# A change to a kernel

A Trainium2 kernel in Tile. Each change is traced through the code before it is run; then its result is given, and at the end why.

## The inputs

From the reference program:

~~~python
D_MODEL = 4096
BATCH = 1
SEQ = 256
DEPTH = 1
MIX_WIDTH = D_MODEL
ML_HEADS = 8
ML_DV = MIX_WIDTH // 2 // ML_HEADS
ML_DQK = ML_DV // 2
ML_WIDTH = ML_HEADS * ML_DV
ML_QK_WIDTH = ML_HEADS * ML_DQK
ML_CHUNK = 64
ML_CONV = 4
NSA_HEADS = 16
NSA_HD = (MIX_WIDTH - ML_WIDTH) // NSA_HEADS
NSA_GROUPS = 4
NSA_HPG = NSA_HEADS // NSA_GROUPS
NSA_WIDTH = NSA_HEADS * NSA_HD
NSA_KV_WIDTH = NSA_GROUPS * NSA_HD
CMP_STRIDE = 16
CMP_LEN = 2 * CMP_STRIDE
CMP_HIDDEN = 2 * NSA_HD
SEL_LEN = 64
SEL_TOPK = 16
SEL_QBLOCK = 64
WIN = 512
WIN_QBLOCK = 128
N_BRANCH = 3
REL_BUCKETS = 32
REL_MAX_DIST = 128
PLE_DIM = 256
EPS = 1e-6
NEG_INF = -1e30
FORCE_SCORE = 1e4
IN_SPLITS = (ML_QK_WIDTH, ML_QK_WIDTH, ML_WIDTH, ML_WIDTH, ML_WIDTH, ML_HEADS, ML_HEADS,
             NSA_WIDTH, NSA_KV_WIDTH, NSA_KV_WIDTH, NSA_KV_WIDTH, NSA_KV_WIDTH,
             NSA_KV_WIDTH, NSA_KV_WIDTH, NSA_HEADS * N_BRANCH, NSA_WIDTH)
IN_WIDTH = sum(IN_SPLITS)
_drawn_inputs = setup_inputs
def setup_inputs(seed: int = 0) -> dict:
    key = jax.random.key(seed)
    ks = jax.random.split(key, 20)
    L = DEPTH
    def nrm(k, shape, s):
        return s * jax.random.normal(k, shape, jnp.float32)
    return {
        'x': nrm(ks[0], (BATCH, SEQ, D_MODEL), 1.0),
        'p': nrm(ks[1], (DEPTH, BATCH, SEQ, PLE_DIM), 1.0),
        'norm_w': 1.0 + nrm(ks[2], (L, D_MODEL), 0.05),
        'w_in': nrm(ks[3], (L, D_MODEL, IN_WIDTH), D_MODEL ** -0.5),
        'ml_conv_w': nrm(ks[4], (L, ML_CONV, 2 * ML_QK_WIDTH), ML_CONV ** -0.5),
        'ml_i_bias': nrm(ks[5], (L, ML_HEADS), 0.1),
        'ml_f_bias': 3.0 + nrm(ks[6], (L, ML_HEADS), 0.5),
        'ml_head_norm_w': 1.0 + nrm(ks[7], (L, ML_HEADS, ML_DV), 0.05),
        'nsa_q_norm_w': 1.0 + nrm(ks[8], (L, NSA_HD), 0.05),
        'nsa_k_norm_w': 1.0 + nrm(ks[9], (L, N_BRANCH, NSA_HD), 0.05),
        'cmp_pe_k': nrm(ks[10], (L, CMP_LEN, NSA_HD), 0.1),
        'cmp_pe_v': nrm(ks[11], (L, CMP_LEN, NSA_HD), 0.1),
        'cmp_k_w1': nrm(ks[12], (L, CMP_LEN * NSA_HD, CMP_HIDDEN), (CMP_LEN * NSA_HD) ** -0.5),
        'cmp_k_w2': nrm(ks[13], (L, CMP_HIDDEN, NSA_HD), CMP_HIDDEN ** -0.5),
        'cmp_v_w1': nrm(ks[14], (L, CMP_LEN * NSA_HD, CMP_HIDDEN), (CMP_LEN * NSA_HD) ** -0.5),
        'cmp_v_w2': nrm(ks[15], (L, CMP_HIDDEN, NSA_HD), CMP_HIDDEN ** -0.5),
        'rel_bias': nrm(ks[16], (REL_BUCKETS, NSA_HEADS), 0.5),
        'w_out': nrm(ks[17], (L, MIX_WIDTH, D_MODEL), MIX_WIDTH ** -0.5),
        'ple_proj': nrm(ks[18], (L, PLE_DIM, D_MODEL), PLE_DIM ** -0.5),
        'ple_gate': nrm(ks[19], (L, D_MODEL, D_MODEL), D_MODEL ** -0.5),
    }
def setup_inputs(seed=0):
    import zlib
    import numpy as np
    out = dict(_drawn_inputs(seed))
    spreads = {}
    factors = {'ml_i_bias': 64.0,
     'ml_head_norm_w': 5.669,
     'nsa_q_norm_w': 8.0,
     'nsa_k_norm_w': 8.0,
     'cmp_pe_k': 8.0,
     'cmp_pe_v': 5.381,
     'rel_bias': 6.063}
    for name, (base, spread) in spreads.items():
        noise = np.random.default_rng([zlib.crc32(name.encode()), seed]).standard_normal(out[name].shape)
        drawn = base * np.exp(spread * noise) if base else spread * noise
        out[name] = __import__('jax').numpy.asarray(drawn.astype(out[name].dtype))
    for name, factor in factors.items():
        out[name] = (out[name] * factor).astype(out[name].dtype)
    return out
~~~

## The kernel

This version passes the check below. Parts that the changes do not touch are left out, as marked.

~~~python
from collections import deque
from contextlib import ExitStack
import numpy as np
import concourse.bass as bass
import concourse.tile as tile
from concourse import mybir
from concourse._compat import with_exitstack
from concourse.masks import make_identity
F32 = mybir.dt.float32
F32R = mybir.dt.float32r
AF = mybir.ActivationFunctionType
OP = mybir.AluOpType
AX = mybir.AxisListType
S = 256
D = 4096
EPS = 1e-6
NEG = -1e30
NCMP = 15
HD = 128
COLS = {"kc": 10256, "vc": 10768, "ks": 11280, "vs": 11792, "kw": 12304, "vw": 12816}
COLS.update({f"nq{i}": 8208 + 512 * i for i in range(4)})
COLS.update({f"mq{i}": 512 * i for i in range(2)})
COLS.update({f"mk{i}": 1024 + 512 * i for i in range(2)})
COLS.update({f"mv{i}": 2048 + 512 * i for i in range(4)})
GATES = [("nz", 0), ("nz", 1), ("mz", 0), ("mo", 0), ("mz", 1), ("mo", 1)]
GATE0 = {"nz": 13376, "mz": 6144, "mo": 4096}
PAIRS = [("kc", "vc"), ("ks", "kw"), ("vs", "vw"), ("mv0", "mv1"), ("mv2", "mv3")]
SINGLES = ["nq0", "nq1", "nq2", "nq3", "mq0", "mk0", "mq1", "mk1"]
P1, P2, P3, P4, P5 = range(-11, -6)
LOOK = 3
RAWB = 6
MIXED = (3, 5, 7, 9, 11, 13)
MORE = 1
def _plan(head, mixed, between, tail):
    p = [("C", k) for k in head]
    for m, k in zip(mixed, between):
        ms = m if isinstance(m, tuple) else (m,)
        p += [("a", x) for x in ms] + [("C", k)] + [("c", x) for x in ms]
    return p + [("C", k) for k in tail]
PROJ = [("p", 0), ("p", 1)]
# ... lines 41 to 52 stand in the diff
    "x": {9: ("sq", None), 11: ("pt", None), 3: ("qt", None), 5: ("qt", None), 1: ("b", 0)},
    "y": {3: ("qt", None), 5: ("qt", None), 7: ("sq", None), 13: ("pt", None), 9: ("b", 0), 11: ("b", 1), 1: ("a", 0)},
}
HOMES["r"] = HOMES["y"]
PLANS[-1] = PLANS[3] = SHIFT
PLANS[0] = _plan((0, 1, 2, 3, 4, 5, 6, 7), (9, 11, 13), (8, 10, 12), (14, 15))
PLANS[4] = PLANS[0][:8] + PROJ + PLANS[0][8:]
PLANS.update({g: _plan((0,), (), (), ()) + PROJ + _plan((1,), MIXED, (2, 4, 6, 8, 10, 12), (14, 15)) for g in (5, 6, 7)})
class Acc:
    def __init__(self, n):
        self.n, self.i, self.t = n, 0, None
@with_exitstack
def hymba_block(ctx: ExitStack, tc: tile.TileContext, a, out: bass.AP):
    nc = tc.nc
    MM = nc.tensor.matmul
    cp = ctx.enter_context(tc.tile_pool(name="consts", bufs=1))
    sm_ = ctx.enter_context(tc.tile_pool(name="smalls", bufs=1))
    wk = ctx.enter_context(tc.tile_pool(name="work", bufs=1))
    psp = ctx.enter_context(tc.tile_pool(name="psum", bufs=1, space=bass.MemoryType.PSUM))
    drp = ctx.enter_context(tc.tile_pool(name="dram", bufs=1, space=bass.MemoryType.DRAM))
    ctx.enter_context(tc.manual_schedule())
    def bank(bset, i, shape):
        if bset:
            return side(i, shape)
        return psp.tile(shape, F32, tag=f"mm{i // 2}", name=f"mm{i // 2}", bufs=2)
    def side(i, shape):
        return psp.tile(shape, F32, tag=f"sd{i}", name=f"sd{i}")
    def utile(shape):
        return wk.tile(shape, F32, tag="u", name="u", bufs=3)
    def sqtile(shape):
        return wk.tile(shape, F32, tag="sq", name="sq")
    def stile(shape):
        return wk.tile(shape, F32, tag="s", name="s", bufs=3)
    def pttile(shape):
        return wk.tile(shape, F32, tag="pt", name="pt", bufs=2)
    def small(shape, tag, bufs=2):
        return sm_.tile(shape, F32, tag=tag, name=tag, bufs=bufs)
    def const(name, shape):
        t = cp.tile(shape, F32, name=name + "_c")
        nc.gpsimd.dma_start(t, a[name])
        return t
    sm_.tile([128, 16], F32, name="pad")
    nw = cp.tile([128, 32], F32, name="nw")
    nc.scalar.dma_start(nw, a["nw"])
    warm = utile([128, 512])
    nc.vector.memset(warm, 0.0)
    nc.scalar.activation(warm[:, 0:1], warm[:, 1:2], AF.Copy)
    wps = side(3, [128, 512])
    for _ in range(3):
        MM(wps, warm[:, 128:256], warm, start=True, stop=True)
    idn = cp.tile([128, 128], F32, name="idn")
# ... lines 104 to 122 left out
    rt = cp.tile([128, 2], F32, name="rt")
# ... lines 124 to 128 left out
    kct = cp.tile([128, 4, NCMP], F32, name="kct")
    vcmp = wk.tile([128, 4, 128], F32, tag="vcmp", name="vcmp")
    mrow = cp.tile([8, 256], F32, name="mrow")
    gt = cp.tile([128, 3, 8], F32, name="gt")
    em = cp.tile([128, 2, 8], F32, name="em")
    hss = cp.tile([128, 2, 8], F32, name="hss")
    rr = cp.tile([128, 2, 8], F32, name="rr")
    mrow_d = drp.tile([8, 256], F32, name="mrow_d")
    rext_d = drp.tile([16, 384], F32, name="rext_d")
    fifo, urgent, dry = deque(), deque(), []
    shut = [None]
    behind = deque()
    done = set()
    def step(queues=None):
        for queue in queues or (urgent, fifo):
            while queue:
                try:
                    next(queue[0])
                    return True
                except StopIteration:
                    queue.popleft()
        return False
    def step_dry():
        for g in list(dry):
            got = next(g, g)
            if got is g:
                dry.remove(g)
            elif got == "wait":
                continue
            return True
        return False
    def require(flag):
        n = 0
        while flag not in done:
            n += 1
            assert (step() or step_dry()) and n < 10000, flag
    def rsqrt(dst, src, n):
        nc.scalar.activation(dst, src, AF.Sqrt, scale=1.0 / n, bias=epst[0:dst.shape[0]])
        nc.vector.reciprocal(dst, dst)
    def scaled(dst, ps, t, eng):
        if eng:
            nc.scalar.activation(dst, ps, AF.Copy, scale=rt[:, t:t + 1])
        else:
            nc.vector.tensor_scalar(dst, ps, rt[:, t:t + 1], None, op0=OP.mult)
    nat = [None] * 4
    def t_rms():
        ssq = small([128, 2, 4], "ssq")
        def load(j):
            nat[j] = wk.tile([128, 2, 1024], F32, tag=f"nat{j % 2}", name=f"xn{j}")
            nc.sync.dma_start(nat[j], a["x"][:, j * 1024:(j + 1) * 1024].rearrange("(t p) c -> p t c", p=128))
        while "x15" not in done:
            yield "wait"
        load(0)
        yield "wait"
        yield "wait"
        load(1)
        for j in range(4):
            for _ in range(3):
                yield "wait"
            for t in range(2):
                nc.scalar.activation(nat[j][:, t], nat[j][:, t], AF.Square, accum_out=ssq[:, t, j:j + 1])
                yield
            if j < 2:
                load(j + 2)
        ss = small([128, 2], "ss")
        nc.vector.tensor_reduce(ss, ssq, axis=AX.X, op=OP.add)
        yield
        rsqrt(rt, ss, D)
        nc.vector.tensor_scalar(cw, knw, qnw[:, 0:1], HD ** -0.5, op0=OP.mult, op1=OP.mult)
        done.add("rt")
        yield
    def t_onehot():
        held["oh"] = wk.tile([33, 864], F32, tag="sq", name="oh")
        nc.gpsimd.dma_start(held["oh"], a["onehot"])
        yield
    def t_tables():
        oh = held.pop("oh")
        p0 = side(0, [16, 384])
        MM(p0, rel33, oh[:, 0:384], start=True, stop=True)
        p1 = side(1, [128, 15, 16])
        for c in range(15):
            i0 = 384 + 128 - 16 * c - 31 + 255
            MM(p1[:, c, :], oh[:, i0:i0 + 128], rel33, start=True, stop=True)
            if c % 5 == 4:
                yield
        rext = stile([16, 384])
        nc.vector.tensor_copy(rext, p0)
        nc.gpsimd.dma_start(rext_d, rext)
        nc.vector.tensor_copy(biasc[:, 0:15], p1)
        yield
    def evac_u(ps, flag):
        u = utile([128, 2, 512])
        scaled(u[:, 0], ps[0], 0, True)
        scaled(u[:, 1], ps[1], 1, False)
        done.add(flag)
        return u
    def transposed(u, t):
        p = side(t, [128, 4, 128])
        for i in range(4):
            nc.tensor.transpose(p[:, i, :], u[:, t, i * 128:(i + 1) * 128], idn)
        return p
    held = {}
    def t_c2(us):
        for kv in range(2):
            u = us[1 - kv]
            ct = wk.tile([128, 4, 256], F32, tag="qt", name="ct", bufs=2)
            held[f"c{kv}"] = ct
            pp = [transposed(u, 0), transposed(u, 1)]
            yield
            nc.scalar.activation(ct[:, :, 0:128], pp[0], AF.Copy)
            nc.vector.tensor_copy(ct[:, :, 128:256], pp[1])
            yield
        done.add("ct")
    xq = [None] * 4
    def t_xp():
        while "ct" not in done:
            yield "wait"
# ... lines 246 to 266 left out
    def t_small_a():
# ... lines 268 to 276 left out
        dry.append(t_onehot())
        yield
    def t_small_b():
# ... lines 280 to 315 left out
        nc.scalar.activation(em, p[:, 3:5, :], AF.Exp, scale=-1.0)
        yield
    def normed(u):
# ... lines 319 to 325 left out
        nc.scalar.activation(ss, ss, AF.Sqrt, scale=1.0 / HD, bias=epst)
# ... lines 327 to 330 left out
    def t_kk(us):
# ... lines 332 to 338 left out
        def root(br):
            nc.scalar.activation(ss[br], ss[br], AF.Sqrt, scale=1.0 / HD, bias=epst)
# ... lines 341 to 344 left out
        def keep(br, pp):
            kh, kl = held["kh"], held["kl"]
            c = cw[:, br + 1:br + 2]
            for t in range(2):
                r = slice(t * 128, (t + 1) * 128)
                nc.scalar.activation(kh[:, :, br, r], pp[t], AF.Copy, scale=c)
# ... lines 351 to 382 left out
    def t_cmp_b():
# ... lines 384 to 416 left out
        nc.scalar.activation(kn, pk, AF.Copy, scale=ss[0:60, 0:1])
# ... lines 418 to 424 left out
    def t_evac(ps, flag):
        held[flag] = evac_u(ps, flag)
        unread.append(flag)
        yield
    def t_nq(flag, g):
# ... lines 430 to 508 left out
        def bias_max(i):
            h, t = units[i]
            n = 128 * (t + 1)
            sb[i] = stile([128, 2, n])
            nc.vector.tensor_tensor(sb[i], psd[i], tb.pop(i)[:, n - 1::-1][:, None, :].to_broadcast([128, 2, n]), op=OP.add)
            mx[i] = small([128, 2], "mx2", 3)
            nc.vector.tensor_reduce(mx[i], sb[i], axis=AX.X, op=OP.max, negate=True)
        def expo(i):
            sums[i] = small([128, 2], "sm2", 3)
            for b in range(2):
                nc.scalar.activation(sb[i][:, b], sb[i][:, b], AF.Exp, bias=mx[i][:, b:b + 1],
                                     accum_out=sums[i][:, b:b + 1])
        def coef(i):
            h, t = units[i]
            nc.vector.reciprocal(sums[i], sums[i])
            nc.vector.tensor_mul(sums[i], sums[i], sg4[:, t, 4 * g + h, 1:3])
        def scale(i):
            for b in range(2):
                nc.scalar.activation(sb[i][:, b], sb[i][:, b], AF.Copy, scale=sums[i][:, b:b + 1])
        def trans(i):
            h, t = units[i]
            psd[i] = side(1, [128, 2, t + 1, 128])
            for b in range(2):
                for s in range(t + 1):
                    nc.tensor.transpose(psd[i][:, b, s, :], sb[i][:, b, s * 128:(s + 1) * 128], idn)
        def copy_pt(i):
            h, t = units[i]
            ptb[i] = pttile([128, 2, t + 1, 128])
            nc.vector.tensor_copy(ptb[i], psd[i])
        def pv(i):
            h, t = units[i]
            if h == 0:
                o[t] = side(2 + t, [128, 4, 128])
            for b in range(2):
                for s in range(t + 1):
                    MM(o[t][:, h, :], ptb[i][:, b, s, :], v[:, s, b, g * 128:(g + 1) * 128],
                       start=(h == 0 and b == 0 and s == 0), stop=False)
            if h == 3:
                MM(o[t].rearrange("p h d -> p (h d)"), cm["pct"][:, t, :], cm["bd"].rearrange("p h d -> p (h d)"),
                   start=False, stop=True)
        def out_t(t):
            nc.scalar.activation(y[:, t, (g % 2) * 512:(g % 2) * 512 + 512], o[t].rearrange("p h d -> p (h d)"), AF.Copy)
        def at(f, i):
            if 0 <= i < 8:
                f(i)
        branch = compressed()
        for i in range(11):
            at(scores, i)
            at(trans, i - 2)
            next(branch, None)
            at(pv, i - 3)
# ... lines 560 to 568 stand in the diff
                y = nat[2 + g // 2]
                out_t(0)
            if i == 10:
                out_t(1)
                done.add(f"nq{g}")
            yield
    def t_mqk(flag, k, j):
        u = held.pop(flag)
        pp = [transposed(u, 0), transposed(u, 1)]
        unread.remove(flag)
        c = utile([128, 4, 264])
        nc.gpsimd.memset(c[:, :, 0:3], 0.0)
        yield
        nc.scalar.activation(c[:, :, 3:131], pp[0], AF.Copy)
        nc.vector.tensor_copy(c[:, :, 131:259], pp[1])
        yield
        acc = sqtile([128, 4, 256])
        for h in range(4):
            w = cwt[:, 8 * k + 4 * j + h]
            nc.vector.tensor_scalar(acc[:, h], c[:, h, 0:256], w[:, 0:1], None, op0=OP.mult)
            for i in range(1, 4):
                nc.vector.scalar_tensor_tensor(acc[:, h], c[:, h, i:i + 256], w[:, i:i + 1], acc[:, h],
                                               op0=OP.mult, op1=OP.add)
            yield
        r = wk.tile([128, 4, 256], F32, tag="qt", name="mqk", bufs=2)
        nc.scalar.activation(r, acc, AF.Silu)
        held[f"m{k}"] = r
        yield
    def t_mlstm(j):
        q, k, v = held["m0"], held["m1"], held[f"mv{j}"]
        mbs = {}
        def load_m(hl):
            mbs[hl] = wk.tile([128, 2, 128], F32, tag="tb", name="mb", bufs=3)
            nc.gpsimd.dma_start(mbs[hl], bass.AP(tensor=mrow_d.tensor, offset=mrow_d.offset + (4 * j + hl) * 256,
                                                 ap=[[0, 128], [1, 256]]))
        for hl in range(2):
            load_m(hl)
        y = nat[j] = wk.tile([128, 2, 1024], F32, tag=f"nat{j}", name=f"y{j}")
        yield
        st = [{} for _ in range(4)]
        def scores(hl):
            ps = st[hl]["ps"] = side(hl % 2, [128, 3, 128])
            MM(ps[:, 0:2, :].rearrange("p a b -> p (a b)"), k[:, hl, 0:128], q[:, hl, :], start=True, stop=True)
            MM(ps[:, 2, :], k[:, hl, 128:256], q[:, hl, 128:256], start=True, stop=True)
        def decay(hl):
            h, mb = 4 * j + hl, mbs.pop(hl)
            if hl + 2 < 4:
                load_m(hl + 2)
            w = st[hl]["w"] = stile([128, 3, 128])
            tm = st[hl]["tm"] = stile([128, 2, 128])
            nc.vector.tensor_tensor(tm, mb, future[:, None, :].to_broadcast([128, 2, 128]), op=OP.add)
            nc.scalar.activation(w[:, 1], mb[:, 1], AF.Exp, bias=gt[:, 1, h:h + 1], scale=-1.0)
        def decay2(hl):
            h, w, tm = 4 * j + hl, st[hl]["w"], st[hl]["tm"]
            nc.scalar.activation(w[:, 0], tm[:, 0], AF.Exp, bias=gt[:, 0, h:h + 1], scale=-1.0)
            nc.scalar.activation(w[:, 2], tm[:, 1], AF.Exp, bias=gt[:, 2, h:h + 1], scale=-1.0)
# ... lines 625 to 633 left out
        def normal(hl):
# ... lines 635 to 643 left out
            for t in range(2):
                nc.scalar.activation(jk[:, t], n[t][:, 0:256], AF.Square, scale=dn[:, t:t + 1],
                                     accum_out=hss[:, t, h:h + 1])
                nc.scalar.activation(y[:, t, hl * 256:hl * 256 + 256], n[t][:, 0:256], AF.Copy, scale=dn[:, t:t + 1])
# ... lines 648 to 662 left out
    def mixed_tiles(kp, which):
        tag, i = HOMES[which][kp]
        if tag == "pt":
            return [wk.tile([128, 4, 128], F32R, tag="pt", name="cb", bufs=2) for _ in range(2)]
# ... lines 667 to 673 left out
    def t_mix(kps, flag, after=None, gap=0):
        f = {}
        while after and after not in done:
            yield "wait"
        for i in range(len(kps) + 1):
            if i:
                nc.vector.tensor_sub(cb[flag, kps[i - 1]][1], f[i - 1], cb[flag, kps[i - 1]][0])
                done.add(f"{flag}{kps[i - 1] // 2}m")
            if i == len(kps):
                return
            c, b = kps[i] // 2, 2 * (kps[i] % 2)
            v = f[i] = stile([128, 4, 128])
            nc.vector.tensor_add(v.rearrange("p a t -> p (a t)"), sh[c][:, b:b + 2].rearrange("p k t -> p (k t)"),
                                 sl[c][:, b:b + 2].rearrange("p k t -> p (k t)"))
            for _ in range(1 + gap):
                yield
            nc.vector.tensor_sub(v[:, 3:0:-2], v[:, 1::-1], v[:, 3:0:-2])
            nc.vector.tensor_sub(v[:, 0], v[:, 0], v[:, 3])
            nc.vector.tensor_sub(v[:, 2], v[:, 2], v[:, 0])
            for _ in range(1 + gap):
                yield
            cb[flag, kps[i]] = mixed_tiles(kps[i], flag)
            nc.scalar.activation(cb[flag, kps[i]][0], v, AF.Copy)
            yield
    def t_stat(chunks, weighted, bset=1, pace=2, pause=0):
        def chunk(c, col0, gate, flag):
# ... lines 700 to 709 left out
            for half in range(2):
                p, hs = pp[half], slice(2 * half, 2 * half + 2)
                w = [hnw[:, col0 // 128 + 2 * half + i:col0 // 128 + 2 * half + i + 1] for i in range(2)] if scales else None
                if 2 * c + half in MIXED and c >= 4:
                    f[half] = stile([128, 4, 128])
                    if scales:
                        for i in range(2):
                            nc.scalar.activation(f[half][:, 2 * i:2 * i + 2].rearrange("p a t -> p (a t)"), p[:, i],
                                                 AF.Copy, scale=w[i])
# ... lines 719 to 722 left out
                if scales:
                    for i in range(2):
                        nc.scalar.activation(sh[c][:, 2 * half + i], p[:, i], AF.Copy, scale=w[i])
# ... lines 726 to 757 left out
        while under_way or waiting:
            for _ in range(len(under_way)):
                g = under_way.popleft()
                if next(g, g) is not g:
                    under_way.append(g)
            if waiting and pause <= 0 and waiting[0][2] in done:
                g = chunk(*waiting.popleft())
                next(g)
                under_way.append(g)
# ... lines 767 to 770 left out
    def gemm_unit(src, mm, pre=None, post=None, kind="wide"):
        units.append(dict(src=src, mm=mm, pre=pre, post=post, kind=kind))
    ngroup = [0]
    evq = []
    def wide_group(name, w, stat_flag, post, marks=None, after=None):
# ... lines 776 to 778 left out
        evq.append(flag)
# ... lines 780 to 806 left out
    def add(*gens):
        fifo.extend(gens)
    xraw = {}
    def split_x(k):
# ... lines 811 to 814 left out
        nc.scalar.activation(sh[c][:, kk], x, AF.Copy, scale=nw[:, k:k + 1])
        nc.vector.scalar_tensor_tensor(sl[c][:, kk], x, nw[:, k:k + 1], sh[c][:, kk],
                                       op0=OP.mult, op1=OP.subtract)
    def evac(ps, flag):
        while len(unread) > 1:
            assert step()
        urgent.append(t_evac(ps, flag))
    def p1_post(name):
        kind, i = name[:2], int(name[2:])
        def post(ps, flag):
# ... lines 825 to 829 left out
            if name == "nq3":
                dry.append(t_mix((9, 11), "w", "nq3"))
                dry.append(t_mix((3, 5), "w", "nq3"))
            if name == "mk0":
                add(t_mlstm(0))
                dry.append(t_mix((13, 7), "w", "ml0"))
        return post
    def small_group():
# ... lines 838 to 840 left out
        evq.append(flag)
# ... lines 842 to 844 left out
        for u in range(4):
# ... lines 846 to 850 left out
            gemm_unit(a["w_small"][u], mm, pre if u == 0 else None,
                      (lambda: urgent.append(t_fold(box["ps"], flag))) if u == 3 else None, kind="narrow")
    cbox = {}
    def cmp_unit(u):
# ... lines 855 to 859 left out
        def mm(raw, _):
# ... lines 861 to 866 left out
        gemm_unit(a["w1"][u], mm, pre, (lambda: urgent.append(t_cmp_a(cbox["ps"]))) if u == 15 else None, kind="raw")
# ... lines 868 to 891 left out
        nc.vector.scalar_tensor_tensor(nd[:, 1, 512:1024], p7, -1.0, nd[:, 1, 512:1024], op0=OP.mult, op1=OP.add)
        done.add(f"oth{g}")
        yield
        nc.vector.tensor_add(nd[:, 1, 0:512], nd[:, 1, 0:512], v)
        nc.vector.tensor_add(nd[:, :, 512:1024], nd[:, :, 512:1024], x[:, None, :].to_broadcast([128, 2, 512]))
        done.add(f"mix{g}")
        yield
    def t_x1_own(g, own):
        while f"mix{g}" not in done:
            yield
        for j in range(2):
            for t in range(2):
                c = nat[g][:, t, 512 - 512 * j:1024 - 512 * j]
                nc.vector.tensor_add(c, own[t][j].t, c)
        done.add(f"own{g}")
        yield
    dst, same = {}, {}
    def t_in_oth(g, oth):
        p1, q5, q6, p7 = (o.t for o in oth)
        same[g] = (lambda x: x.rearrange("p (h d) -> p h d", d=256)) if g in (P4, P5) else (lambda x: x)
        f = same[g]
        if g in (P1, P2):
            us = held[f"u{g}"] = [utile([128, 2, 512]), utile([128, 2, 512])]
            d = dst[g] = lambda j, t: us[j][:, t]
        elif g == P3:
            kept = held["v"] = wk.tile([128, 2, 2, 512], F32, tag="b", name="vsw")
            d = dst[g] = lambda j, t: kept[:, t, 1 - j]
        else:
            n = g - P4
            mv = wk.tile([128, 2080], F32, tag="ab"[n], name="mv")
            kept = held[f"mv{n}"] = mv[:, 0:2056].rearrange("p (t h d) -> p t h d", t=2, h=4)
            nc.gpsimd.memset(kept[:, :, :, 256:257], 1.0)
            d = dst[g] = lambda j, t: kept[:, t, 2 - 2 * j:4 - 2 * j, 0:256]
        x, v = stile([128, 512]), stile([128, 512])
        nc.scalar.activation(x, q6, AF.Copy)
        nc.scalar.activation(d(1, 0), f(p1), AF.Copy)
        nc.vector.tensor_sub(v, p1, x)
        yield
        nc.vector.tensor_sub(d(0, 0), f(q5), f(v))
        nc.vector.tensor_add(d(1, 1), f(p7), f(v))
        yield
        nc.vector.scalar_tensor_tensor(d(0, 1), f(p7), -1.0, d(0, 0), op0=OP.mult, op1=OP.add)
        done.add(f"oth{g}")
        done.add(f"mix{g}")
        yield
    def t_in_own(g, own):
        while f"mix{g}" not in done:
            yield
        d, f = dst[g], same[g]
        for j in range(2):
            for t in range(2):
                nc.vector.tensor_add(d(j, t), f(own[t][j].t), d(j, t))
        done.add(f"own{g}")
        yield
        for j in range(2):
            for t in range(2):
                nc.scalar.activation(d(j, t), d(j, t), AF.Copy, scale=rt[:, t:t + 1])
            yield
        if g == P1:
            add(t_c2(held.pop(f"u{g}")), t_small_a())
            dry.extend([t_xp(), t_mix((1,), "u", "xq3")])
        elif g == P2:
            add(t_tables(), t_kk(held.pop(f"u{g}")))
        elif g == P4:
# ... lines 956 to 962 stand in the diff
        tmp = utile([128, 2, 512])
        x, v = us[0][:, 0], tmp[:, 1]
        nc.scalar.activation(tmp[:, 0], q6, AF.Copy)
        nc.scalar.activation(us[1][:, 0], p1, AF.Copy)
        nc.vector.tensor_sub(v, p1, tmp[:, 0])
        yield
        nc.vector.tensor_sub(x, q5, v)
        nc.vector.tensor_add(us[1][:, 1], p7, v)
        yield
        nc.vector.scalar_tensor_tensor(us[0][:, 1], p7, -1.0, x, op0=OP.mult, op1=OP.add)
        done.add(f"oth{g}")
        done.add(f"mix{g}")
        yield
    def t_out_own(g, own, us, pj):
        while f"mix{g}" not in done:
            yield
        x1 = nat[g - 4]
        if g == 7:
            parts = [(j, t, c) for j in range(2) for t in range(2)
                     for c in ((slice(0, 256), slice(256, 512)) if t and j else (slice(0, 512),))]
            for i in range(len(parts) + 1):
                if i < len(parts):
                    j, t, c = parts[i]
                    nc.vector.tensor_add(us[j][:, t, c], own[t][j].t[:, c], us[j][:, t, c])
                    nc.scalar.activation(us[j][:, t, c], us[j][:, t, c], AF.Sigmoid)
                if i:
                    j, t, c = parts[i - 1]
                    w, c0 = us[j][:, t, c], 512 - 512 * j + c.start
                    n = c.stop - c.start
                    nc.vector.tensor_tensor(w, w, pj[:, j, t, c], op=OP.mult)
                    nc.vector.tensor_add(w, w, x1[:, t, c0:c0 + n])
                    nc.sync.dma_start(out[t * 128:(t + 1) * 128, 3072 + c0:3072 + c0 + n], w)
            done.add("own7")
            return
        for j in range(2):
            for t in range(2):
                nc.vector.tensor_add(us[j][:, t], own[t][j].t, us[j][:, t])
        done.add(f"own{g}")
        yield
        for j in range(2):
            u = us[j]
            nc.scalar.activation(u, u, AF.Sigmoid)
            nc.vector.tensor_tensor(u, u, pj[:, j], op=OP.mult)
            yield
            c0 = 512 - 512 * j
            nc.vector.tensor_add(u, u, x1[:, :, c0:c0 + 512])
            nc.gpsimd.dma_start(out[:, (g - 4) * 1024 + c0:(g - 4) * 1024 + c0 + 512].rearrange("(t p) c -> p t c", p=128), u)
            yield
    def t_gate_own(g, own, us):
        while f"mix{g}" not in done:
            yield
        for j in range(2):
            for t in range(2):
                nc.vector.tensor_add(us[j][:, t], own[t][j].t, us[j][:, t])
        done.add(f"own{g}")
# ... lines 1018 to 1020 left out
        for j in range(2):
            u, c0 = us[j], 512 - 512 * j
            for t in range(2):
                nc.scalar.activation(u[:, t], u[:, t], AF.Sigmoid if kind == "mo" else AF.Silu, scale=rt[:, t:t + 1])
# ... lines 1025 to 1032 left out
                nc.vector.tensor_tensor(y[:, :, c0:c0 + 512], y[:, :, c0:c0 + 512], u, op=OP.mult)
            yield
    def emit(seq):
        for acc, s, m in seq:
            MM(acc.t, s, m, start=acc.i == 0, stop=acc.i == acc.n - 1)
            acc.i += 1
    def pair_group(g, w, stat):
        plan = PLANS[g]
        bset = g % 2 if g >= -6 else 0
        mixset = "u" if g < P5 else "w" if g == P5 else stat
        before = evq[-2:]
        evq.extend([f"own{g}"] * 2)
        nC, nM = (sum(1 for kind, _ in plan if kind == x) for x in "Ca")
        own = [[Acc(6 * nC + (0 if (t, j) == (1, 0) else 3 * nM)) for j in range(2)] for t in range(2)]
        oth = [Acc(3 * nM) for _ in range(4)]
        us, pj, raw, left, tail = [], {}, {}, {c: 2 for c in range(8)}, []
        def start():
            if g <= -6:
                for flag in before:
                    require(flag)
            else:
                require(f"oth{g - 1}")
            if g in (0, 4):
                require(f"{stat}1")
            for i, (t, j) in enumerate(((0, 0), (1, 0), (0, 1), (1, 1))):
                own[t][j].t = bank(bset, i, [128, 512])
        def start_oth():
            if g < -6:
                while fifo:
                    step([fifo])
                shut[0] = f"oth{g}"
            else:
                require(f"own{g - 1}" if g > -6 else "ml1")
            require(f"{stat}7")
            if g >= 4:
                require(f"pj{g}")
            for i in range(4):
                oth[i].t = bank(1 - bset, i, [128, 512])
        def blocks(kp):
            c, b = kp // 2, 2 * (kp % 2)
            return lambda k, t: (sh[c][:, b + k, t * 128:(t + 1) * 128], sl[c][:, b + k, t * 128:(t + 1) * 128])
        def product(acc, st, hi, lo):
            return [(acc, st[0], hi), (acc, st[1], hi), (acc, st[0], lo)]
        def both(*products):
            emit([p for ps in zip(*products) for p in ps])
        def mixed(kp, i):
            s = mixset if (mixset, kp) in cb else "w"
            return cb[s, kp][0][:, i], cb[s, kp][1][:, i]
        def new_activations(g, chunks, b):
            if g < 0:
                add(t_stat([(c, (c * 512 + 2048) % 4096, f"p1_{c}", f"y{c}") for c in chunks], range(16), b, pace=1 + b, pause=1 - b))
# ... lines 1084 to 1090 stand in the diff
                if not left[kp // 2]:
                    done.add(f"p{1 + (g == 3)}_{kp // 2}")
        first, first_a = [True], [True]
        def unit(src, split, mm, kp=None, opens=False, post=None):
            def pre():
                if first[0]:
                    start()
                    first[0] = False
                if kp is not None:
                    require(f"{mixset}{kp // 2}m" if opens else f"{stat}{kp // 2}")
                if opens and first_a[0]:
                    start_oth()
                    first_a[0] = False
            units.append(dict(src=src, mm=mm, pre=pre, post=post, kind="pair", split=split))
        def sums(kp, k):
            r0, r = raw[kp]
            if k == 0:
                nc.vector.tensor_add(r0[:, 1], r0[:, 1], r0[:, 0])
                nc.vector.tensor_add(r0[:, 0], r0[:, 0], r[:, 0])
            else:
                nc.vector.tensor_add(r[:, 0], r[:, 0], r0[:, 1])
                nc.vector.tensor_add(r[:, 1], r[:, 1], r[:, 0])
        opened = deque()
        def split_and_sum(r, kp=None):
            hl = split_all(r)
            if opened and opened[0][0] != kp:
                sums(*opened.popleft())
            return hl
        def c_unit(kp, k, last):
            split = split_and_sum
            def mm(hi, lo):
                bl = blocks(kp)
                if last:
                    tail.append((bl, k, hi, lo))
                    if len(tail) < (4 if g == 7 else 2):
                        return
                    if g < -6:
                        for j in range(2):
                            for bl, k_, hi, lo in tail:
                                both(*(product(own[t][j], bl(k_, t), hi[:, j], lo[:, j]) for t in range(2)))
                        return
                    order = [(t, j) for j in range(2) for t in range(2)]
                    seq = [(b, i) for b in order[0:2] for i in range(3)] + [(b, 3) for b in order[0:2]]
                    for (t, j), i in seq + [(b, i) for b in order[2:4] for i in range(4)]:
                        bl, k_, hi, lo = tail[i]
                        emit(product(own[t][j], bl(k_, t), hi[:, j], lo[:, j]))
                    return
                for j in range(2):
                    both(*(product(own[t][j], bl(k, t), hi[:, j], lo[:, j]) for t in range(2)))
            def post():
# ... lines 1141 to 1143 left out
        def a_units(kp):
# ... lines 1145 to 1147 left out
            def split2(r):
                raw[kp].append(r)
                opened.extend(((kp, 0), (kp, 1)))
# ... lines 1151 to 1153 left out
            def mm2(hi, lo):
                both(product(own[0][0], mixed(kp, 2), hi[:, 0], lo[:, 0]),
                     product(own[0][1], blocks(kp)(1, 0), hi[:, 1], lo[:, 1]))
            unit(w[kp, 0], split1, mm1, kp, True)
            unit(w[kp, 1], split2, mm2, kp, True)
        def c_units(kp, last):
# ... lines 1160 to 1162 left out
            def mm2(hi, lo):
                both(product(oth[2], mixed(kp, 0), hi[:, 0], lo[:, 0]),
                     product(own[1][1], blocks(kp)(1, 1), hi[:, 1], lo[:, 1]))
            def post():
                finish(kp)
                if last:
                    urgent.append(t_in_oth(g, oth) if g < -6 else t_x1_oth(g, oth) if 0 <= g < 4 else t_out_oth(g, oth, us))
                    if g in (-1, 3):
                        new_activations(g, range(2), 0)
            unit(None, lambda _: split_and_sum(raw[kp][0], kp), mm1)
            unit(None, lambda _: split_and_sum(raw[kp][1], kp), mm2, post=post)
        def p_unit(j):
            box = {}
            def pre():
                require("p")
                require(f"own{g - 1}")
# ... lines 1179 to 1197 left out
            units.append(dict(src=a["ple_proj"][2 * (g - 4) + 1 - j], mm=mm, pre=pre, post=lambda: urgent.append(t_pj()),
                              kind="pair", split=lambda r: split_all(r)))
        marks = max(i for i, (kind, _) in enumerate(plan) if kind == "c")
        for i, (kind, kp) in enumerate(plan):
            if kind == "C":
                for k in range(2):
                    if g == P3 and i < 4:
# ... lines 1205 to 1222 left out
        def end():
            if fin:
                fin()
            if g < -6:
                urgent.append(t_in_own(g, own))
                require(f"own{g}")
            elif g < 0:
                urgent.append(t_gate_own(g, own, us))
            elif g < 4:
                urgent.append(t_x1_own(g, own))
            else:
                urgent.append(t_out_own(g, own, us, pj[0]))
# ... lines 1235 to 1246 left out
    for g in (P1, P2, P3, P4):
        pair_group(g, a["w_ip"][g - P1], "x")
        if g == P1:
# ... lines 1250 to 1252 left out
    pair_group(P5, a["w_ip"][P5 - P1], "x")
# ... lines 1254 to 1268 left out
            for j in range(2):
                nc.sync.dma_start(raws[n][:, j], units[n]["src"][:, j])
        else:
            nc.sync.dma_start(raws[n], units[n]["src"])
    held_raw = [0]
    def split_tiles():
        return (wk.tile([128, 2, 512], F32R, tag="whi", name="whi", bufs=LOOK + 1),
                wk.tile([128, 2, 512], F32R, tag="wlo", name="wlo", bufs=LOOK + 1))
    def split_all(r, keep=False):
        hi, lo = split_tiles()
        nc.scalar.activation(hi, r, AF.Copy)
        nc.vector.tensor_sub(lo, r, hi)
        held_raw[0] -= not keep
        return hi, lo
    def split_one(r):
        hi, lo = split_tiles()
        nc.scalar.activation(hi[:, 0], r[:, 1], AF.Copy)
        nc.vector.tensor_sub(lo[:, 0], r[:, 1], hi[:, 0])
        return hi, lo
    def split(n):
        r = raws.pop(n, None)
        if n == 0:
            hi, lo = split_tiles()
            for j in range(2):
                split_x(j)
                nc.scalar.activation(hi[:, j], r[:, j], AF.Copy)
                nc.vector.tensor_sub(lo[:, j], r[:, j], hi[:, j])
            splits[n] = (hi, lo)
            held_raw[0] -= 1
            return
        if n < 16:
            split_x(2 * n)
            split_x(2 * n + 1)
            if n == 15:
                done.add("x15")
        if units[n]["kind"] == "raw":
            splits[n] = (r, None)
        elif units[n]["kind"] == "narrow":
            hl = wk.tile([128, 8, 128], F32R, tag="whi", name="whl", bufs=LOOK + 1)
            nc.scalar.activation(hl[:, :, 0:64], r, AF.Copy)
            nc.vector.tensor_sub(hl[:, :, 64:128], r, hl[:, :, 0:64])
            splits[n] = (hl, None)
            held_raw[0] -= 1
        elif units[n]["kind"] == "pair":
            splits[n] = units[n]["split"](r)
        else:
            splits[n] = split_all(r)
    N = len(units)
    loads = deque(n for n in range(N) if units[n]["src"] is not None)
    def load_some():
        while loads and held_raw[0] < RAWB:
# ... lines 1320 to 1326 stand in the diff
    for n in range(N):
        un = units[n]
        late = un.get("late")
        if n + LOOK < N and not late:
            split(n + LOOK)
        while behind:
            behind.popleft()()
        load_some()
        if un["pre"]:
            un["pre"]()
        un["mm"](*splits.pop(n))
        if un["kind"] == "raw":
            held_raw[0] -= 1
        if un["post"]:
            un["post"]()
        if late:
            split(n + LOOK)
        if n >= 3:
            step([urgent])
            if shut[0] is None or shut[0] in done:
                step([fifo])
            step_dry()
    while step() or step_dry():
        pass
def _bucket(dist):
    n = np.maximum(dist, 0)
    nf = np.maximum(n, 1).astype(np.float32)
    large = 16 + (np.log(nf / np.float32(16)) / np.float32(np.log(8.0)) * np.float32(16)).astype(np.int32)
    return np.where(n < 16, n, np.minimum(large, 31))
def _onehot():
    d = np.concatenate([np.arange(384) - 128, np.arange(480) - 255])
    o = np.zeros((33, d.size), np.float32)
    o[np.where(d < 0, 32, _bucket(d)), np.arange(d.size)] = 1.0
    return o
def _blocks(w, cols):
    k = w.shape[0]
    o = np.empty((len(cols), k // 256, 128, 2, 512), w.dtype)
    for g, c in enumerate(cols):
        b = w[:, c:c + 512]
        o[g] = b.reshape(k // 256, 2, 128, 512).transpose(0, 2, 1, 3)
    return o
def _pairs(w):
    return np.ascontiguousarray(w.reshape(16, 2, 128, -1, 2, 512)[:, :, :, :, ::-1].transpose(3, 0, 1, 2, 4, 5))
def _layout(i):
    x = i["x"][0]
    w_in = i["w_in"][0]
    wide = [512 * n for n in range(8)]
    c = np.ascontiguousarray
    t = np.arange(256)[:, None]
    valid = (t >= 16 * np.arange(NCMP)[None] + 31).astype(np.float32)
    ar = {
# ... lines 1378 to 1417 left out
~~~

## The check

Each version is built for the chip and then run in the instruction-level simulator with its race detector on. The run must end, and the outputs must be finite and agree with the reference within bounds. A version can fail by a data race, a semaphore race, a deadlock, NaN or inf, wrong values, a read of memory that it has not written, or a refusal by the build. The simulator fills memory that was never written with NaN and refuses most reads of bytes that still belong to an earlier tile. Tile gives a tile its slot at its first write; tiles of one tag take their slots in the order in which the code first writes them, while other ready work may be reordered; a deadlock over slots is found when the kernel is built.

## Change 1, to the kernel above

~~~diff
--- before.py
+++ after.py
@@ -41,12 +41,14 @@
 FULL = _plan((0,), (3, 5, 7, (9, 11), 13, 1), (2, 4, 6, 8, 10, 12), (14, 15))
 SHIFT = _plan((0,), MIXED, (1, 2, 4, 6, 8, 10), (12, 14, 15))
 PLANS = {g: FULL for g in (-5, -4, -3, -2, 1, 2)}
-PLANS[P1] = _plan(range(9), (9, 11, 13), (10, 12, 14), (15,))
-PLANS[P2] = _plan((0, 1, 2, 4), (9, 11, 13, 3, 5), (6, 8, 10, 12, 14), (7, 15))
-PLANS[P3] = _plan((0, 1, 2, 4, 6, 8), (9, 11, 13, (3, 5)), (7, 10, 12, 14), (15,))
+PLANS[P1] = _plan(range(9), (9, 11), (10, 12), (13, 14, 15))
+PLANS[P2] = _plan((0, 1, 2, 4), (9, 11, 13, 3), (6, 8, 10, 12), (5, 7, 14, 15))
+PLANS[P3] = _plan((0, 1, 2, 4, 6), (9, 11, (13, 3), (5, 7)), (8, 10, 12, 14), (15,))
 PLANS[P4] = _plan((0,), (9, 11, 13, 3, (5, 7), 1), (2, 4, 6, 8, 10, 12), (14, 15))
 PLANS[P5] = _plan((0, 1, 2, 4), (3, 5, (9, 11), 7, 13), (6, 8, 10, 12, 14), (15,))
-PLANS[-6] = _plan((0, 1, 2, 3, 4, 5, 6, 8), ((7, 9), (13, 11)), (10, 12), (14, 15))
+PLANS[-6] = _plan((0, 1, 2, 3, 4, 5, 6, 8), (7, 9, 13), (10, 11, 12), (14, 15))
+PLANS[-5] = _plan((0,), (7, 9, 13, (11, 3), 5, 1), (2, 4, 6, 8, 10, 12), (14, 15))
+PLANS[1] = _plan((0,), (9, 11, 13, (3, 5), 7, 1), (2, 4, 6, 8, 10, 12), (14, 15))
 HOMES = {
     "u": {9: ("nat2", 0), 11: ("nat2", 1), 13: ("nat3", 0), 7: ("nat3", 1), 3: ("a", 0), 5: ("a", 1), 1: ("qt", None)},
     "w": {9: ("nat1", 0), 11: ("nat1", 1), 3: ("b", 0), 5: ("b", 1), 13: ("a", 0), 7: ("a", 1)},
@@ -560,9 +562,8 @@
             at(bias_max, i)
             at(copy_pt, i - 2)
             at(expo, i)
-            at(coef, i)
             if i < 8:
-                behind.append(lambda i=i: scale(i))
+                behind.append(lambda i=i: (coef(i), scale(i)))
             if i == 6:
                 if g % 2 == 0:
                     nat[2 + g // 2] = wk.tile([128, 2, 1024], F32, tag=f"nat{2 + g // 2}", name=f"y{2 + g // 2}")
@@ -956,7 +957,7 @@
             add(t_cmp_b(), t_small_b())
         elif g == P5:
             add(t_mlstm(1))
-            dry.extend([t_mix((9,), "x"), t_mix((11,), "x", "ml1"), t_mix((3, 5, 1), "x", "ml1")])
+            dry.extend([t_mix((9,), "x"), t_mix((11, 3, 5, 1), "x", "ml1", gap=1)])
     def t_out_oth(g, oth, us):
         p1, q5, q6, p7 = (o.t for o in oth)
         us[:] = [utile([128, 2, 512]), utile([128, 2, 512])]
@@ -1084,7 +1085,7 @@
             else:
                 add(t_stat([(c, c * 512, f"p2_{c}", f"r{c}") for c in chunks], (), b, pace=1 + b, pause=1 - b))
             if b:
-                add(t_mix((3, 5, 7, MORE), "y") if g < 0 else t_mix((3, 5, 7), "r", gap=1))
+                add(t_mix((3, 5, 7, MORE), "y", gap=2) if g < 0 else t_mix((3, 5, 7), "r", gap=2))
         def finish(kp):
             if g in (-1, 3):
                 left[kp // 2] -= 1
@@ -1320,7 +1321,7 @@
             held_raw[0] += 1
             load(loads.popleft())
     load_some()
-    dry.extend([t_rms(), t_mix((9, 11, 13), "u", "x15"), t_mix((3, 5, 7), "u", "rt")])
+    dry.extend([t_rms(), t_mix((9, 11), "u", "x15"), t_mix((13, 3, 5, 7), "u", "own-11")])
     for n in range(LOOK):
         split(n)
         load_some()
~~~

### Trace

**Step 1. Hunks in order.**
- Plans: P1 mixes (9, 11) in place of (9, 11, 13). P2 and P3 are reshuffled, -6 mixes 7, 9, 13, and -5 and 1 get plans of their own. Touched: unit counts, `Acc` counts, and the order in which mixed tiles are needed.
- `t_nq`: `coef(i)` moves into the `behind` lambda, before `scale(i)`. Touched: the `sums` tiles, tag `sm2`, bufs 3.
- P5's `t_in_own`: two "x" mixers become one, (11, 3, 5, 1), with gap=1. Tags `s`, `pt`, `qt`, `b`.
- "y" and "r" mixers: gap=2.
- Start of the dry list: `t_mix((9, 11), "u", "x15")` and `t_mix((13, 3, 5, 7), "u", "own-11")`. The second one waited on "rt" before.

**Step 2. Do the plans cover every kp once?**
- P1: 0–8, 9, 11, 10, 12, 13, 14, 15, sixteen in all.
- P2: 0, 1, 2, 4, then 9, 11, 13, 3, then 6, 8, 10, 12, then 5, 7, 14, 15.
- P3: 0, 1, 2, 4, 6, then 9, 11, 13, 3, 5, 7, then 8, 10, 12, 14, then 15. Its first four entries are still 0, 1, 2, 4, which is what `if g == P3 and i < 4` sees.
- -6: 0–6, 8, then 7, 9, 13, then 10, 11, 12, then 14, 15.
- -5 and 1: kp 0, seven mixed, six between, and 14, 15.

Each `zip` has equal lengths. The `Acc` totals come from `nC` and `nM` of the same plan, so start and stop still fall on the first and last product.

**Step 3. How many units has P1 now?** Each "C" makes two units (`for k in range(2)`), each "a" two and each "c" two. Before: 13·2 + 3·4 = 38, so the last was n = 37. After: 14·2 + 2·4 = 36, so the last is n = 35. Group P1 is built first, as `split(0)` with its pair-shaped `r[:, j]` fits. The sequence is C0–C8 at n = 0–17, a9 at 18–19, C10 at 20–21, c9 at 22–23, a11 at 24–25, C12 at 26–27, c11 at 28–29, C13 at 30–31, C14 at 32–33 and C15 at 34–35. P1 thus ends two units sooner. The question is whether anything paced by unit count must be finished before P1's end.

**Step 4. What does P1's end read?** `end()` does `urgent.append(t_in_own(g, own))` and `require(f"own{g}")`. `t_in_oth` was queued at n = 29 and its three parts run at n = 29, 30 and 31, so "mix-11" is done. The `require` therefore takes one `step()`: the four adds, `done.add("own-11")`, yield. Back in the main loop at n = 35, `step([urgent])` resumes the same generator. Its next lines are `nc.scalar.activation(d(j, t), d(j, t), AF.Copy, scale=rt[:, t:t + 1])` for j = 0. So `rt` is read at n = 35, before that trip's `step_dry()`.

**Step 5. When is `rt` written?** The write is `rsqrt(rt, ss, D)` in `t_rms`, which stands first in `dry`. Each `step_dry()` advances it exactly once. "x15" is set in `split(15)`, called at n = 12 since LOOK = 3. From there:
- n = 12: `load(0)`, wait. n = 13: wait.
- n = 14: `load(1)`, first wait of j = 0. n = 15, 16: waits. n = 17, 18: the two Squares.
- n = 19–21: waits of j = 1 (`load(2)` at 19). n = 22, 23: Squares.
- n = 24–26: waits of j = 2 (`load(3)` at 24). n = 27, 28: Squares.
- n = 29–31: waits of j = 3. n = 32, 33: Squares.
- n = 34: `tensor_reduce` into `ss`, yield.
- n = 35: `rsqrt(rt, ss, D)`, in the `step_dry()` at the end of the trip.

In the old plan the read came at n = 37, two trips after the write. Now the read at n = 35 comes first in code order, by one call.

**Step 6. Can an extra `step_dry()` close that gap?** Only `require` makes extra calls. The mixer (9, 11) starts at n = 12 and sets "u4m" at n = 15. It is skipped at n = 17 and 18, where `t_rms` yields work, and it sets "u5m" at n = 20. The units that need those flags are n = 18 and n = 24, so neither `require` turns. `require("x7")` in `start_oth` concerns chunks split by n = 12. `before` is empty for the first group. `require("own-11")` is served by `urgent`. Nothing printed adds a dry step, and the new mixer on "own-11" pulls on nothing. No printed `require("rt")` stands on this path. The lines 1235 to 1246 and 124 to 128 are left out and could hold a guard or an early write of `rt`; none is printed.

**Step 7. Does the hardware or Tile mend it?** Dependencies follow the access history in code order, so a read emitted before the only write gets no wait on it; the later write becomes the one that waits. The `scale` pointer operand would fetch bytes of `rt` that nothing has written, in a constant tile that has had no first write.

**Step 8. The mixers.** "own-11" is set before P2 opens, and 13 and 3 come first in the mixer, as P2 needs. Homes keep index 0 before index 1: 13 before 7 in `nat3`, 3 before 5 in `a`. `start_oth` empties `fifo` before the side banks are taken, so a `require` there runs only dry work. The merged "x" mixer delivers 11, 3, 5, 1 in the order that -5 opens them, and holds one `s` tile at a time instead of two. kp 7 and 13 fall back to "w" in `mixed`, as in the old -6; the source of flags "x3m" and "x6m" is not printed.

**Step 9. `coef` in `behind`.** The lambda binds i and runs `coef` before `scale`, so the reciprocal and the multiply by `sg4` are emitted before the scale reads `sums`. `trans(i)` is two calls later, as it was for `scale`. Three `sm2` slots cover the longer life at one call per unit. The longer gaps only add yields.

**Step 10. Weighing.** The plan counts, homes and `coef` move hold up. P1's shortening leaves `t_in_own` reading `rt` one dry step before `t_rms` writes it, on every schedule, since code order decides it. The forecast is a read of memory never written; NaN in the projections would be the same fault seen later. The remaining doubt is an unprinted guard.

Verdict before the run: it reads memory that it has not written, or goes out of bounds (chance of passing: 25 in 100).

### Result

The version read memory that it had not written, or went out of bounds.

~~~text
RuntimeError: Attempt to read data for sbuf tensor rt_113 (id: 22) accessed memory that's uninitialized
~~~

## Trying a fix

Steps 4 and 5 found it: the uninitialized `rt_113` is the tile `rt`, read by `t_in_own` at n = 35 before that trip's `step_dry()` emits `rsqrt(rt, ss, D)`. The repair must run that write before `t_in_own` is queued, since `step()` would otherwise advance the reader first.

~~~diff
--- before.py
+++ after.py
@@ -1226,4 +1226,5 @@
                 fin()
             if g < -6:
+                require("rt")
                 urgent.append(t_in_own(g, own))
                 require(f"own{g}")
~~~

At the end of P1 `urgent` is empty and `fifo` likely is too, so `require("rt")` makes one dry call, which runs `rsqrt` and sets the flag before the reader is queued. Later groups find it set. The shorter P1 plan stays. The new risk is small: the mixer on "own-11" starts one dry step sooner. A fault hidden in the later plans or mixers, whose flags partly rest on left-out lines, is the larger doubt. Chance of passing: 80 in 100.

The patched version passed the check.

The run confirms that the write now precedes the read; the patched version was not run on a chip. The patch cures the fault. It gives up `rsqrt` following the `own-11` adds: Vector's reciprocal now stands before them. The cause's "must run that write before `t_in_own` is queued" is too strong: it need only precede the scaling read, and a faster `t_rms` would serve too. The forecast's empty `fifo` was a guess at left-out lines.

## Why change 1 failed

Code order decides the case: Tile takes dependencies from the order in which the code emits accesses, so a read emitted before the tile's only printed write waits on nothing.

In the passing kernel only two extra units of P1, paced one dry call each, protected the read.

A chip would be harmed, by the code: the j = 0 scaling would use whatever bytes `rt` held, and no wait orders it after the write (not run). The j = 1 scaling comes at n = 36.

The trace in hindsight. The forecast and its cause were right. Steps 3 to 5 decided it, and they hold when recounted.

Step 8 is false in "one `s` tile at a time instead of two": `step_dry()` returns after the first generator that yields work, so the old mixers ran one after the other and also held one.

Step 9 is false in "the longer life": `scale(i)` was already the last reader of `sums` and already in `behind`, so the life is unchanged.

Step 3's placing of P1 first, step 4's call of `end()` at P1's last unit, step 6's missing guard and step 8's "x3m" and "x6m" rested on left-out lines. The result settles the guard. The patched version passed with all the plans, mixers and the `coef` change kept.

To carry over. When a change moves the trip in which a read is emitted, or the trip in which a paced generator emits the write that the read needs, recount the trip of the write and of the first read, including the order of calls within one trip.
